# A change to a kernel

A Trainium2 kernel in Tile for eight cores. Each change is traced through the code before it is run; then its result is given, and at the end why.

## The inputs

From the reference program:

~~~python
D_MODEL = 1024
BATCH = 1
SEQ = 512
DEPTH = 2
HEAD_DIM = 64
SC_WIDTH = 512
SC_TAPS = 3
DA_HEADS = 8
DA_WIDTH = DA_HEADS * HEAD_DIM
DA_PAIRS = ((128, 1), (512, 4), (2048, 16))
CC_WIDTH = 512
CC_TAPS = 31
SB_HEADS = 8
SB_WIDTH = SB_HEADS * HEAD_DIM
BLOCK_Q = 128
D_FF = 2816
FFN_TAPS = 3
REL_BUCKETS = 32
REL_MAX_DIST = 2048
EPS = 1e-6
N_EVEN = (DEPTH + 1) // 2
N_ODD = DEPTH // 2
EVEN_IN = 3 * SC_WIDTH + 3 * DA_WIDTH
EVEN_MIX = SC_WIDTH + DA_WIDTH
ODD_IN = 2 * CC_WIDTH + 3 * SB_WIDTH
ODD_MIX = CC_WIDTH + SB_WIDTH
kernel_name = "hybrid_shortconv_dilated_conformer_stickbreak"
_drawn_inputs = setup_float32
def setup_float32(seed: int = 0) -> dict:
    key = jax.random.key(0)
    ks = jax.random.split(key, 20)
    nrm = lambda k, shape, scale: jax.random.normal(k, shape, jnp.float32) * scale
    return {
        "x": nrm(ks[0], (BATCH, SEQ, D_MODEL), 1.0),
        "norm_g": 1.0 + nrm(ks[1], (DEPTH, 4, D_MODEL), 0.05),
        "rel_bias": nrm(ks[2], (REL_BUCKETS, DA_HEADS), 0.5),
        "w_in_even": nrm(ks[3], (N_EVEN, D_MODEL, EVEN_IN), D_MODEL ** -0.5),
        "w_out_even": nrm(ks[4], (N_EVEN, EVEN_MIX, D_MODEL), EVEN_MIX ** -0.5),
        "w_sc": nrm(ks[5], (N_EVEN, SC_TAPS, SC_WIDTH), SC_TAPS ** -0.5),
        "w_in_odd": nrm(ks[6], (N_ODD, D_MODEL, ODD_IN), D_MODEL ** -0.5),
        "w_out_odd": nrm(ks[7], (N_ODD, ODD_MIX, D_MODEL), ODD_MIX ** -0.5),
        "w_cc": nrm(ks[8], (N_ODD, CC_TAPS, CC_WIDTH), CC_TAPS ** -0.5),
        "b_cc": nrm(ks[9], (N_ODD, CC_WIDTH), 0.02),
        "ln_cc_g": 1.0 + nrm(ks[10], (N_ODD, CC_WIDTH), 0.05),
        "ln_cc_b": nrm(ks[11], (N_ODD, CC_WIDTH), 0.02),
        "w_up": nrm(ks[12], (DEPTH, D_MODEL, 2 * D_FF), D_MODEL ** -0.5),
        "w_ffn_conv": nrm(ks[13], (DEPTH, FFN_TAPS, D_FF), FFN_TAPS ** -0.5),
        "b_ffn_conv": nrm(ks[14], (DEPTH, D_FF), 0.02),
        "w_down": nrm(ks[15], (DEPTH, D_FF, D_MODEL), D_FF ** -0.5),
    }
def setup_float32(seed=0):
    import zlib
    import numpy as np
    out = dict(_drawn_inputs(seed))
    spreads = {}
    factors = {'b_cc': 3.66, 'ln_cc_b': 7.483, 'b_ffn_conv': 3.616}
    for name, (base, spread) in spreads.items():
        noise = np.random.default_rng([zlib.crc32(name.encode()), seed]).standard_normal(out[name].shape)
        drawn = base * np.exp(spread * noise) if base else spread * noise
        out[name] = __import__('jax').numpy.asarray(drawn.astype(out[name].dtype))
    for name, factor in factors.items():
        out[name] = (out[name] * factor).astype(out[name].dtype)
    return out
def setup_inputs():
    return {k: jnp.asarray(v).astype(jnp.bfloat16) for k, v in setup_float32(0).items()}
~~~

## The kernel

This version passes the check below. Parts that the changes do not touch are left out, as marked.

~~~python
import math
import ml_dtypes
import numpy as np
import concourse.bass as bass
import concourse.tile as tile
from concourse import masks, mybir
BF = mybir.dt.bfloat16
F32 = mybir.dt.float32
ACT = mybir.ActivationFunctionType
ALU = mybir.AluOpType
AX = mybir.AxisListType
GROUPS = [list(range(8))]
P = 128
S = 512
RW = 64
EPS = 1e-6
NEG = -1e30
WT = (128, 128, 96)
# ... lines 19 to 28 left out
def _bias_table():
    d = 511 - np.arange(640)
    dd = np.maximum(d, 1).astype(np.float32)
    large = 16 + (np.log(dd / np.float32(16)) / np.float32(math.log(128)) * np.float32(16)).astype(np.int32)
    large = np.minimum(large, 31)
    b = np.where(d < 16, d, large)
    cnt = (d <= 128).astype(int) + (d % 4 == 0) + (d % 16 == 0)
    ok = (d >= 0) & (cnt > 0)
    t = np.zeros((34, 640), np.float32)
    for x in range(640):
        if ok[x]:
            t[b[x], x] = 1.0
            hi = np.float32(ml_dtypes.bfloat16(math.log(cnt[x])))
            t[32, x] = hi
            t[33, x] = math.log(cnt[x]) - hi
        else:
            t[32, x] = NEG
    return t.astype(ml_dtypes.bfloat16)
def kernel(tc: tile.TileContext, ins: dict, outs: list) -> None:
    nc = tc.nc
    V, A, G, T, SY = nc.vector, nc.scalar, nc.gpsimd, nc.tensor, nc.sync
    x_in = ins["x"][0]
    out = outs[0][0]
    pid = SY.partition_id()
    def gate(dma, after):
        tc.add_manual_dep(
            dma.ins,
            after.ins.name,
            mybir.DependencyInfo(mybir.DependencyClass.Sync, mybir.DependencyReason.DATA),
            reason="gate",
        )
    with tc.manual_schedule(), tc.sbuf_pool(name="cst", bufs=1) as cst, tc.sbuf_pool(name="wk", bufs=1) as wk, tc.sbuf_pool(
        name="wbig", bufs=4
# ... lines 62 to 274 stand in the diff
        rtile("ev", [P, 8, RW])
        for l in range(2):
            for t in range(3):
                rtile(f"f{l}{t}", [P, 8, RW])
        for b in range(3):
            for q in range(3):
                rtile(f"h{b}{q}", [P, 8, 4 if q == 2 else 2, RW])
        rtile("cc", [RW, 8, RW])
        ydr = cst.tile([P, 8, RW], BF, name="r_yd")
# ... lines 284 to 290 stand in the diff
                cc.wait_inc(semof[n], inc, acquire=[rap(n)])
            def gather(n, src, pat):
                inc = cc.remote_dma_broadcast_einops(rap(n), src, remote_sem=semof[n], repeat=pat)
# ... lines 294 to 305 stand in the diff
            def biasmm(a):
                N = (a + 1) * P
                sps[a] = ps(acc)
                for h in range(2):
                    T.matmul(sps[a][:, :N], lhsT=flip[:], rhs=Wt[:, h, P * (3 - a) :], start=h == 0, stop=False, skip_group_check=True)
# ... lines 311 to 318 stand in the diff
            A.activation(qT[64:128], pT[0][64:128], ACT.Copy, scale=0.125)
            gb = wk.tile([RW, S], F32, name="gb", tag="f", bufs=4)
            A.activation(gb[:], pT[0][0:64], ACT.Copy)
            pt = ps(aux, (RW, 3), BF)
            T.transpose(pt[:], rowsS[:], ident[0:3, 0:3])
            colS = wk.tile([RW, 3], F32, name="colS")
            V.tensor_copy(colS[:], pt[:])
            dsc = cst.tile([RW, 3, RW], BF, name="dsc")
            for t in range(3):
                V.tensor_scalar(out=dsc[:, t], in0=ident[0:64, 0:64], scalar1=colS[:, t : t + 1], scalar2=None, op0=ALU.mult)
            biasmm(3)
            biasmm(2)
            qk(3, False)
            qk(2, False)
# ... lines 333 to 339 stand in the diff
            early_cm.__exit__(None, None, None)
            ysE = wk.tile([P, 8, RW], BF, name="ysE")
            den = wk.tile([P, 4], F32, name="den")
            nmx = wk.tile([P, 4], F32, name="nmx")
            rdn = wk.tile([P, 4], F32, name="rdn")
            prs = {}
            up = wk.tile([RW, 2 + S], BF, name="up")
            for a in QO:
                N = (a + 1) * P
                V.reduce_max(nmx[:, a : a + 1], sps[a][:, :N], axis=AX.X, negate=True)
                prs[a] = wk.tile([P, S], BF, name="pr", bufs=4)
                A.activation(prs[a][:, :N], sps[a][:, :N], ACT.Exp, bias=nmx[:, a : a + 1], accum_out=den[:, a : a + 1])
            A.activation(vT[64:128], pT[2][64:128], ACT.Copy)
            V.memset(up[:, 0:2], 0.0)
            vr = wk.tile([P, 4, RW], BF, name="vr")
            pv = ps(aux, (P, 4, RW), BF)
            oT = ps(aux)
            def pnorm(a):
                N = (a + 1) * P
                V.reciprocal(rdn[:, a : a + 1], den[:, a : a + 1])
                V.tensor_scalar(out=prs[a][:, :N], in0=prs[a][:, :N], scalar1=rdn[:, a : a + 1], scalar2=None, op0=ALU.mult)
            pps, pts = {}, {}
            def ptrans(a, pr):
                pps[a] = ps(acc, (P, 4, P), BF)
                for b in range(a + 1):
                    T.transpose(pps[a][:, b], pr[:, b * P : (b + 1) * P], ident[:])
            def pevac(a, eng):
                pts[a] = wk.tile([P, 4, P], BF, name="pTs", bufs=4)
                if eng is A:
                    A.activation(pts[a][:, : a + 1], pps[a][:, : a + 1], ACT.Copy)
                else:
                    V.tensor_copy(pts[a][:, : a + 1], pps[a][:, : a + 1])
            def pv_mm(a, oT, vr):
                for b in range(a + 1):
                    T.matmul(oT[64:128, a * P : a * P + P], lhsT=vr[:, b], rhs=pts[a][:, b], start=b == 0, stop=b == a, skip_group_check=True)
# ... lines 375 to 378 left out
            for b in range(4):
                T.transpose(pv[:, b], vT[64:128, b * P : (b + 1) * P], ident[64:128, 64:128])
# ... lines 381 to 383 left out
            V.tensor_tensor(up[:, 2:], pT[2][0:64], gc[:], op=ALU.mult)
            V.tensor_copy(vr[:], pv[:])
            pevac(0, V)
            cps = ps(acc)
            for t in range(3):
                T.matmul(cps[0:64, :], lhsT=dsc[:, t], rhs=up[:, t : t + S], start=t == 0, stop=t == 2)
            V.tensor_tensor(ysE[0:64].rearrange("p s f -> p (s f)"), cps[0:64, :], gb[:], op=ALU.mult)
            pv_mm(3, oT, vr)
            for a in (2, 1, 0):
                pv_mm(a, oT, vr)
            A.activation(ysE[64:128].rearrange("p s f -> p (s f)"), oT[64:128, :], ACT.Copy)
# ... lines 395 to 413 stand in the diff
                A.activation(sq[:], xT[:], ACT.Square, accum_out=sx[:])
                xxc["s"] = sx
# ... lines 416 to 424 stand in the diff
                for o, c0, n in ((0, 256, 64), (128, 320, 32)):
                    for h in range(2):
                        eng.tensor_copy(wab[:, :, o + h * n : o + h * n + n], wup[l][:, :, h * 352 + c0 : h * 352 + c0 + n])
# ... lines 428 to 436 stand in the diff
                n = {0: 0, 1: 0}
                tot = sum(len(it) * len(cs) for it, cs in groups) // 2
                for items, cs in groups:
                    for l, w in items:
                        for c in cs:
                            for h in range(2):
                                c0 = h * 512 + c * 256
                                T.matmul(mix[c][h * 64 : h * 64 + 64, 0:256], lhsT=l, rhs=w[:, c0 : c0 + 256], start=n[c] == 0, stop=n[c] == tot - 1, skip_group_check=True)
                            n[c] += 1
                return mix
            def root(sp):
                sdv = wk.tile([P, 1], F32, name="sd", bufs=4)
                A.activation(sdv[:], sp, ACT.Sqrt, bias=epst[:])
                rsv = wk.tile([P, 1], F32, name="rs", bufs=4)
                V.reciprocal(rsv[:], sdv[:])
                return rsv
            CS = (slice(0, 256), slice(256, 512))
            def norm_res(mix, j, b, nxt_act):
                last = b is None
                wz = ps(acc)
                sq = wk.tile([P, S], BF, name="nsq", bufs=1)
                ssv = wk.tile([P, 2], F32, name="ssv", bufs=2)
                st = wk.tile([P, 2, 2], F32, name="st", bufs=2)
                tg = wk.tile([P, S], F32, name="tg", tag="f", bufs=4)
                tx = wk.tile([P, 256], BF, name="tx")
                tgg = wk.tile([P, S], BF, name="tgg")
# ... lines 463 to 471 stand in the diff
                    A.activation(sq[:, CS[c]], tg[:, CS[c]], ACT.Square, accum_out=st[:, 0, c : c + 1])
                A.activation(sq[:, CS[0]], mix[0][:, 0:256], ACT.Square, accum_out=ssv[:, 0:1])
                scale(0)
                if not last:
                    xdot(0)
                A.activation(sq[:, CS[1]], mix[1][:, 0:256], ACT.Square, accum_out=ssv[:, 1:2])
                for c in range(2):
                    T.matmul(sp1[:], lhsT=pair[:], rhs=ssv[:, c : c + 1], start=c == 0, stop=c == 1)
                if not last:
                    tsq(0)
                scale(1)
                if not last:
                    xdot(1)
                rsv = root(sp1[:])
                if last:
                    xf = []
                    for h in range(2):
                        xf.append(late.tile([P, 256], BF, name=f"xf{h}"))
                        V.scalar_tensor_tensor(out=xf[h][:], in0=tg[:, CS[h]], scalar=rsv[:], in1=xT[:, CS[h]], op0=ALU.mult, op1=ALU.add)
                    return xf
                tsq(1)
                warm(wz, 3)
                w1 = wk.tile([P, 6], F32, name="w1", bufs=2)
                xg = wk.tile([P, S], BF, name="xg")
                def newx(c):
                    V.scalar_tensor_tensor(out=xg[:, CS[c]], in0=tgg[:, CS[c]], scalar=rsv[:], in1=xgp[:, CS[c]], op0=ALU.mult, op1=ALU.add)
                V.scalar_tensor_tensor(out=w1[:, 1:3], in0=st[:, 0], scalar=rsv[:], in1=st[:, 1], op0=ALU.mult, op1=ALU.add, accum_out=w1[:, 3:4])
                T.matmul(sp2[:], lhsT=pair[:], rhs=w1[:, 3:4], start=True, stop=True)
                newx(0)
                newx(1)
# ... lines 502 to 544 stand in the diff
                G.tensor_tensor(dcc[sl], ident[sl, sl].unsqueeze(1).to_broadcast([64, 16, RW]), colB[sl, 27:43].unsqueeze(2).to_broadcast([64, 16, RW]), op=ALU.mult)
            def ffn(l, b):
                w = wup[l]
                names = ("A", "B", "g0", "g1", "u0", "u1")
# ... lines 549 to 555 stand in the diff
                        elif n == "B":
                            for h in range(2):
                                T.matmul(tl[n][h * 64 : h * 64 + 64, 0:256], lhsT=wab[:, k, 128:192], rhs=r[:, h * 4 : h * 4 + 4], **kw)
                        else:
                            c0 = (352 if n[0] == "u" else 0) + int(n[1]) * P
                            T.matmul(tl[n][:], lhsT=w[:, k, c0 : c0 + P], rhs=r, **kw)
                def tap(t, i, sl=slice(0, P)):
                    return colB[sl, t * 6 + l * 3 + i : t * 6 + l * 3 + i + 1]
                def bias(t, sl=slice(0, P)):
                    return colB[sl, 18 + 2 * t + l : 19 + 2 * t + l]
                for ks in KP[:2]:
                    for n in names[:4]:
                        mm(n, ks)
                if l == 0:
                    xx_mm()
                    xx_fin()
                gp = wk.tile([96, 2 + S], BF, name="gp", bufs=1)
                V.memset(gp[:, 0:2], 0.0)
                mm("A", KP[2])
                A.activation(gp[0:64, 2:], tl["A"][0:64], ACT.Copy)
                mm("B", KP[2])
                A.activation(gp[64:96, 2:258], tl["B"][0:32, 0:256], ACT.Copy)
                A.activation(gp[64:96, 258:], tl["B"][64:96, 0:256], ACT.Copy)
                cv2 = late.tile([P, S], F32, name="r", bufs=4)[0:96]
                s96 = slice(0, 96)
# ... lines 581 to 595 left out
                def conv(t):
# ... lines 597 to 601 left out
                    sl = wk.tile([P, S], F32, name="sl", tag="f", bufs=4)
                    A.activation(sl[:], cv[:], ACT.Silu, bias=bias(t))
                    return sl
                def fin_t(t, sl):
                    at = wk.tile([P, 8, RW], BF, name="at", bufs=3)
                    V.tensor_tensor(at[:].rearrange("p s f -> p (s f)"), tl[f"u{t}"][:], sl[:], op=ALU.mult)
                    a2a(f"f{l}{t}", at[:])
                for k in KP:
                    mm("u0", k)
                sl0 = conv(0)
                for k in KP:
                    mm("u1", k)
                s64, s32 = slice(0, 64), slice(64, 96)
                sx = wk.tile([P, S], F32, name="sl", tag="f", bufs=4)
                sy = wk.tile([P, 256], F32, name="sy", tag="f", bufs=4)
                A.activation(sx[64:128], cv2[0:64], ACT.Silu, bias=bias(2, s64))
                sl1 = conv(1)
                A.activation(sy[32:64], cv2[64:96, 0:256], ACT.Silu, bias=bias(2, s32))
                A.activation(sy[96:128], cv2[64:96, 256:], ACT.Silu, bias=bias(2, s32))
                at = wk.tile([P, 8, RW], BF, name="at", bufs=3)
                V.tensor_tensor(at[0:64].rearrange("p s f -> p (s f)"), tl["A"][64:128], sx[64:128], op=ALU.mult)
                preload(ACT.Sqrt)
                fin_t(1, sl1)
                for h in range(2):
                    c = slice(32 + h * 64, 64 + h * 64)
                    V.tensor_tensor(at[64:96, h * 4 : h * 4 + 4].rearrange("p s f -> p (s f)"), tl["B"][c, 0:256], sy[c], op=ALU.mult)
                a2a(f"f{l}2", at[0:96])
                gx = tock()
                wd = wdn[l]
                its = [[(recv[f"f{l}{t}"][0 : WT[t], r], wd[t][0 : WT[t], r]) for r in range(8)] for t in range(3)]
# ... lines 632 to 637 stand in the diff
            for j, pos in ((0, 0), (1, 1), (2, 2), (3, 3), (4, 4)):
                fi.append(lambda j=j, pos=pos: SY.dma_start(out=wio[:, :, pos], in_=wsrc[:, :, j, bass.ds(pid, 1), :].rearrange("p k r c -> p k (r c)")))
            wout1, fw = load_wout(ins["w_out_odd"][0])
            wup[1], fu = load_up(1)
            wdn[1], fd = load_down(1)
            issue(fi + fw[0:1], gf)
            gh = norm_res(mix, 3, 1, ACT.Sigmoid)
            set_xx()
            issue(fw[1:] + fu[0:3], gh)
            G2 = late.tile([P, S + 30], BF, name="G2")
            V.memset(G2[0:64, 0:30], 0.0)
            V.memset(G2[64:128, 0:29], 0.0)
            V.memset(G2[64:128, 541:542], 0.0)
            pO = [ps(acc) for _ in range(2)]
            pV = ps(acc)
# ... lines 653 to 662 stand in the diff
            V.tensor_copy(G2[64:128, 29:541], G2[0:64, 30:542])
            A.activation(qT[64:128], pO[1][0:64], ACT.Copy, scale=0.125)
            A.activation(kT[64:128], pO[1][64:128], ACT.Copy)
            ysC = late.tile([RW, 8, RW], BF, name="ysC")
            ysD = late.tile([P, 8, RW], BF, name="ysD")
            sps = {}
            for a in QO:
                sps[a] = ps(acc)
            cps = ps(acc)
            def conv_cc(i0, i1):
                for i in range(i0, i1):
                    for h in range(2):
                        T.matmul(cps[h * 64 : h * 64 + 64, 0:256], lhsT=dcc[:, i], rhs=G2[:, 2 * i + h * 256 : 2 * i + h * 256 + 256], start=i == 0, stop=i == 15, skip_group_check=True)
# ... lines 676 to 681 left out
            xx_mm()
            mixO = [ps(aux)]
            warm(mixO[0], 6)
# ... lines 685 to 777 left out
            mix = rowproj([(odit, (0,)), (odit, (1,))], mixO)
            gh = norm_res(mix, 5, 2, ACT.Silu)
            issue(fd[4:], gh)
            mix, _ = ffn(1, 2)
            xf = norm_res(mix, 7, None, None)
        fin = wbig.tile([P, 2, 8, 512], BF, tag="big", name="fin")
        with tc.collective(replica_groups=GROUPS, shared_outs=[fin[:, h, :, 0:256] for h in range(2)], sems=2) as c2:
            for h in range(2):
                inc = c2.remote_dma_broadcast_einops(fin[:, h, :, 0:256], xf[h][:], remote_sem=c2.sems[h], repeat="R p f -> S p R f")
                c2.wait_inc(c2.sems[h], inc, acquire=[fin[:, h, :, 0:256]])
# ... lines 788 to 795 left out
~~~

## The check

Each version is built for the chip and then run in the instruction-level simulator with its race detector on. The run must end, and the outputs must be finite and agree with the reference within bounds. A version can fail by a data race, a semaphore race, a deadlock, NaN or inf, wrong values, a read of memory that it has not written, or a refusal by the build. The simulator fills memory that was never written with NaN and refuses most reads of bytes that still belong to an earlier tile. Tile gives a tile its slot at its first write; tiles of one tag take their slots in the order in which the code first writes them, while other ready work may be reordered; a deadlock over slots is found when the kernel is built.

## Change 1, to the kernel above

~~~diff
--- before.py
+++ after.py
@@ -62,213 +62,6 @@
     ) as wbig, tc.psum_pool(name="acc", bufs=6) as acc, tc.psum_pool(name="aux", bufs=2) as aux:
         def ps(pool, shape=(P, S), dt=F32):
             return pool.tile(list(shape), dt, tag="b", name="psb")
-        early_cm = tc.sbuf_pool(name="early", bufs=1)
-        early = early_cm.__enter__()
-        xt = []
-        for i in range(4):
-            t = early.tile([P, 1024], BF, name=f"x{i}")
-            SY.dma_start(out=t[:], in_=x_in[i * P : (i + 1) * P, :])
-            xt.append(t)
-        rb34 = early.tile([34, 1], BF, name="rb34")
-        V.memset(rb34[:], 1.0)
-        zer = cst.tile([P, S], BF, name="zer")
-        V.memset(zer[:], 0.0)
-        epst = cst.tile([P, 1], F32, name="epst")
-        V.memset(epst[:], EPS)
-        scr = cst.tile([P, 1], F32, name="scr")
-        gsc = cst.tile([1, 1], BF, name="gsc")
-        avg = cst.tile([RW, RW], BF, name="avg")
-        V.memset(avg[:], 1.0 / 512)
-        rowsS = early.tile([3, RW], BF, name="rowsS")
-        rowsB = early.tile([P, P], BF, name="rowsB")
-        V.memset(rowsB[:], 0.0)
-        G.dma_start(out=rb34[0:32, :], in_=ins["rel_bias"][:, :])
-        oh = early.tile([34, 640], BF, name="oh")
-        tab = nc.inline_tensor(_bias_table(), name="biastab")
-        G.dma_start(out=oh[:], in_=tab[:])
-        rowsA = early.tile([8, P], BF, name="rowsA")
-        G.dma_start(out=rowsA[:], in_=ins["norm_g"][0, 0].rearrange("(n p) -> n p", p=P))
-        def preload(f):
-            A.activation(scr[:], epst[:], f)
-        preload(ACT.Sqrt)
-        wie = early.tile([P, 8, 3, 2, RW], BF, name="wie")
-        wsrc = ins["w_in_even"][0].rearrange("(k p) (h m r c) -> p k h m r c", p=P, h=2, m=3, r=8)
-        for m in (1, 0, 2):
-            for h in (1, 0):
-                SY.dma_start(out=wie[:, :, m, h, :], in_=wsrc[:, :, h, m, bass.ds(pid, 1), :].rearrange("p k r c -> p k (r c)"))
-        ident = cst.tile([P, P], BF, name="ident")
-        masks.make_identity(nc, ident[:])
-        flip = cst.tile([P, P], BF, name="flip")
-        G.memset(flip[:], 0.0)
-        G.affine_select(out=flip[:], in_=flip[:], compare_op=ALU.not_equal, fill=1.0, base=-127, pattern=[[1, P]], channel_multiplier=1)
-        wf = ins["w_ffn_conv"]
-        bf_ = ins["b_ffn_conv"]
-        wcc = ins["w_cc"][0]
-        rowl = [
-            (rowsS[:], ins["w_sc"][0]),
-            (rowsB[0:6, :], wf[:, :, 0:128].rearrange("l t c -> (l t) c")),
-            (rowsB[6:12, :], wf[:, :, 128:256].rearrange("l t c -> (l t) c")),
-            (rowsB[12:18, 0:96], wf[:, :, 256:352].rearrange("l t c -> (l t) c")),
-            (rowsB[27:42, :].rearrange("i (b c) -> i b c", b=2), wcc[0:30, :].rearrange("(i b) c -> i b c", b=2)),
-            (rowsB[42:43, 0:64], wcc[30:31, :]),
-        ]
-        for t in range(3):
-            rowl.append((rowsB[18 + 2 * t : 20 + 2 * t, 0 : WT[t]], bf_[:, t * 128 : t * 128 + WT[t]]))
-        for h in range(2):
-            rowl.append((rowsB[43:44, h * 64 : h * 64 + 64], ins["b_cc"][:, :]))
-        rowl.append((rowsB[44:52, 0:64], ins["ln_cc_g"][0].rearrange("(r c) -> r c", c=64)))
-        rowl.append((rowsB[52:60, 0:64], ins["ln_cc_b"][0].rearrange("(r c) -> r c", c=64)))
-        for o_, i_ in rowl[:6]:
-            G.dma_start(out=o_, in_=i_)
-        def warm(tl, n):
-            for _ in range(n):
-                T.matmul(tl[:, 0:S], lhsT=zer[:, 0:P], rhs=zer[:], start=True, stop=True, skip_group_check=True)
-        wz = ps(aux)
-        warm(wz, 9)
-        gc0 = early.tile([P, 8], BF, name="gc0")
-        bp = ps(aux, (P, 5))
-        bh = early.tile([P, 10], BF, name="bh")
-        bvh = early.tile([10, P], BF, name="bvh")
-        bdr = nc.dram_tensor("bias_rows", [2, 640], BF, kind="Internal")
-        def bias_mm():
-            for c in range(5):
-                T.matmul(bp[:, c : c + 1], lhsT=oh[:, c * P : c * P + P], rhs=rb34[:], start=True, stop=True)
-        def bias_split():
-            V.tensor_copy(bh[:, 0:5], bp[:])
-            V.tensor_sub(bh[:, 5:10], bp[:], bh[:, 0:5])
-        def bias_row():
-            pt = ps(aux, (P, P), BF)
-            T.transpose(pt[0:10], bh[:], ident[:])
-            pg = ps(acc, (P, 8), BF)
-            T.transpose(pg[:], rowsA[:], ident[0:8, 0:8])
-            return pt, pg
-        def bias_out(pt, pg):
-            V.tensor_copy(bvh[:], pt[0:10])
-            V.tensor_copy(gc0[:], pg[:])
-            SY.dma_start(out=bdr.rearrange("h (c p) -> (h c) p", p=P), in_=bvh[:])
-        hT = early.tile([P, 8, S], BF, name="hT")
-        ss = early.tile([P, 4], F32, name="xss")
-        sd = early.tile([P, 4], F32, name="xsd")
-        rs = early.tile([P, 4], F32, name="xrs")
-        xns, pts = {}, {}
-        def square(i):
-            if i == 1:
-                sq = early.tile([P, 1024], BF, name="xn", bufs=3)
-                V.scalar_tensor_tensor(out=sq[:], in0=xt[i][:], scalar=1.0, in1=xt[i][:], op0=ALU.mult, op1=ALU.mult, accum_out=ss[:, i : i + 1])
-            else:
-                sq = early.tile([P, 1024], BF, name="xsq")
-                A.activation(sq[:], xt[i][:], ACT.Square, accum_out=ss[:, i : i + 1])
-        def root(i):
-            A.activation(sd[:, i : i + 1], ss[:, i : i + 1], ACT.Sqrt, bias=epst[:], scale=1.0 / 1024)
-        def xnorm(i):
-            V.reciprocal(rs[:, i : i + 1], sd[:, i : i + 1])
-            xns[i] = early.tile([P, 1024], BF, name="xn", bufs=3)
-            V.tensor_scalar(out=xns[i][:], in0=xt[i][:], scalar1=rs[:, i : i + 1], scalar2=None, op0=ALU.mult)
-        def xtrans(i):
-            pts[i] = ps(acc, (P, 8, P), BF)
-            for k in range(8):
-                T.transpose(pts[i][:, k], xns[i][:, k * P : (k + 1) * P], ident[:])
-        def fold(m, eng, k0=0, k1=8):
-            w = wie[:, k0:k1, m].rearrange("p k h c -> p k (h c)")
-            eng.tensor_tensor(w, w, gc0[:, k0:k1].unsqueeze(2).to_broadcast([P, k1 - k0, P]), op=ALU.mult)
-        square(0)
-        root(0)
-        square(1)
-        bias_mm()
-        square(2)
-        root(1)
-        root(2)
-        square(3)
-        root(3)
-        xnorm(0)
-        xtrans(0)
-        bias_split()
-        bt = bias_row()
-        warm(wz, 1)
-        xnorm(1)
-        xtrans(1)
-        bias_out(*bt)
-        warm(wz, 1)
-        xnorm(2)
-        xtrans(2)
-        warm(wz, 1)
-        xnorm(3)
-        xtrans(3)
-        warm(wz, 2)
-        V.tensor_copy(hT[:, :, 0:P], pts[0][:])
-        A.activation(hT[:, :, P : 2 * P], pts[1][:], ACT.Copy)
-        fold(1, G)
-        A.activation(hT[:, :, 2 * P : 3 * P], pts[2][:], ACT.Copy)
-        V.tensor_copy(hT[:, :, 3 * P :], pts[3][:])
-        preload(ACT.Exp)
-        fold(0, V)
-        for o_, i_ in rowl[6:]:
-            G.dma_start(out=o_, in_=i_)
-        fold(2, G)
-        xo_b = early.tile([P, S], BF, name="xo_b")
-        for h in range(2):
-            SY.dma_start(out=xo_b[h * 64 : h * 64 + 64, :], in_=x_in[bass.ds(pid * RW, RW), h * 512 : h * 512 + 512])
-        MK = cst.tile([P, S], BF, name="MK")
-        G.memset(MK[:], 0.0)
-        G.affine_select(out=MK[:], in_=MK[:], compare_op=ALU.is_gt, fill=1.0, base=384, pattern=[[-1, S]], channel_multiplier=1)
-        xT = cst.tile([P, S], F32, name="xT")
-        G.tensor_copy(xT[:], xo_b[:])
-        def load_wout(w):
-            t = wbig.tile([P, 8, 1024], BF, tag="big", name="wout")
-            src = w.rearrange("(h r p) n -> h p r n", h=2, p=64)
-            return t, [
-                (lambda h=h, q=q: SY.dma_start(out=t[h * 64 : h * 64 + 64, q * 4 : q * 4 + 4], in_=src[h, :, q * 4 : q * 4 + 4]))
-                for q in range(2)
-                for h in range(2)
-            ]
-        def load_up(l):
-            t = cst.tile([P, 8, 704], BF, name=f"wup{l}")
-            src = ins["w_up"][l].rearrange("(k p) n -> p k n", p=P)
-            return t, [
-                (
-                    lambda h=h, q=q: SY.dma_start(
-                        out=t[:, q * 4 : q * 4 + 4, h * 352 : h * 352 + 352],
-                        in_=src[:, q * 4 : q * 4 + 4, bass.ds(pid * 352 + h * 2816, 352)],
-                    )
-                )
-                for q in range(2)
-                for h in range(2)
-            ]
-        def load_down(l):
-            src = ins["w_down"][l].rearrange("(r c) n -> c r n", c=352)
-            ts, fs = [], []
-            for t in range(3):
-                w = wbig.tile([P, 8, 1024], BF, tag="big", name="wdn")
-                for q in range(4):
-                    fs.append(
-                        lambda w=w, t=t, q=q: SY.dma_start(
-                            out=w[0 : WT[t], q * 2 : q * 2 + 2], in_=src[t * 128 : t * 128 + WT[t], q * 2 : q * 2 + 2]
-                        )
-                    )
-                ts.append(w)
-            return ts, fs
-        def issue(fs, after=None):
-            for i, f in enumerate(fs):
-                d = f()
-                if after is not None:
-                    gate(d, after)
-        def tock():
-            return G.memset(gsc[:], 0.0)
-        wout0, fs = load_wout(ins["w_out_even"][0])
-        issue(fs[0:1])
-        Wt = cst.tile([P, 2, S], BF, name="Wt")
-        for h in range(2):
-            SY.dma_start(out=Wt[:, h], in_=bass.AP(tensor=bdr, offset=h * 640, ap=[[1, P], [1, S]]))
-        issue(fs[1:])
-        gbc = cst.tile([P, 7, S], BF, name="gbc")
-        for h in range(2):
-            SY.dma_start(
-                out=gbc[h * 64 : h * 64 + 64],
-                in_=bass.AP(tensor=ins["norm_g"], offset=1024 + h * 512, ap=[[0, 64], [1024, 7], [1, S]]),
-            )
-        wup = [None, None]
-        wup[0], fs = load_up(0)
-        issue(fs)
         recv = {}
         def rtile(name, shape):
             recv[name] = cst.tile(shape, BF, name="r_" + name)
@@ -284,7 +77,9 @@
         recv["yd"] = ydr
         def rap(n):
             return recv[n][64:128] if n == "yd" else (recv[n][0:96] if n[0] == "f" and n[-1] == "2" else recv[n][:])
-        with tc.collective(replica_groups=GROUPS, shared_outs=[rap(n) for n in recv], sems=len(recv)) as cc:
+        for q in range(3):
+            recv[f"i{q}"] = recv[f"h2{q}"]
+        with tc.collective(replica_groups=GROUPS, shared_outs=[rap(n) for n in recv if n[0] != "i"], sems=len(recv)) as cc:
             semof = {n: cc.sems[i] for i, n in enumerate(recv)}
             def a2a(n, src):
                 inc = cc.remote_dma_broadcast_einops(rap(n), src, remote_sem=semof[n], rearrange="R p S f -> S p R f")
@@ -294,12 +89,208 @@
                 cc.wait_inc(semof[n], inc, acquire=[rap(n)])
             def bcn(ap, n=8):
                 return ap.unsqueeze(1).to_broadcast([ap.shape[0], n, RW])
+            early_cm = tc.sbuf_pool(name="early", bufs=1)
+            early = early_cm.__enter__()
+            xo_b = early.tile([P, S], BF, name="xo_b")
+            for h in range(2):
+                SY.dma_start(out=xo_b[h * 64 : h * 64 + 64, :], in_=x_in[bass.ds(pid * RW, RW), h * 512 : h * 512 + 512])
+            gr = early.tile([16, S], BF, name="gr")
+            A.dma_start(out=gr[:], in_=ins["norm_g"].rearrange("l j (h n) -> (l j h) n", h=2))
+            rb34 = early.tile([34, 1], BF, name="rb34")
+            V.memset(rb34[:], 1.0)
+            zer = cst.tile([P, S], BF, name="zer")
+            V.memset(zer[:], 0.0)
+            epst = cst.tile([P, 1], F32, name="epst")
+            V.memset(epst[:], EPS)
+            scr = cst.tile([P, 1], F32, name="scr")
+            gsc = cst.tile([1, 1], BF, name="gsc")
+            A.dma_start(out=rb34[0:32, :], in_=ins["rel_bias"][:, :])
+            oh = early.tile([34, 640], BF, name="oh")
+            tab = nc.inline_tensor(_bias_table(), name="biastab")
+            A.dma_start(out=oh[:], in_=tab[:])
+            def preload(f):
+                A.activation(scr[:], epst[:], f)
+            preload(ACT.Sqrt)
+            wie = early.tile([P, 8, 3, 2, RW], BF, name="wie")
+            wsrc = ins["w_in_even"][0].rearrange("(k p) (h m r c) -> p k h m r c", p=P, h=2, m=3, r=8)
+            def load_in(m, h):
+                return SY.dma_start(out=wie[:, :, m, h, :], in_=wsrc[:, :, h, m, bass.ds(pid, 1), :].rearrange("p k r c -> p k (r c)"))
+            for m in (1, 0):
+                for h in (1, 0):
+                    load_in(m, h)
+            ident = cst.tile([P, P], BF, name="ident")
+            masks.make_identity(nc, ident[:])
+            selg = early.tile([16, 8, 2, RW], BF, name="selg")
+            G.memset(selg[:], 0.0)
+            G.affine_select(out=selg[:], in_=selg[:], compare_op=ALU.not_equal, fill=1.0, base=0, pattern=[[-2, 8], [-1, 2], [0, RW]], channel_multiplier=1)
+            flip = cst.tile([P, P], BF, name="flip")
+            G.memset(flip[:], 0.0)
+            G.affine_select(out=flip[:], in_=flip[:], compare_op=ALU.not_equal, fill=1.0, base=-127, pattern=[[1, P]], channel_multiplier=1)
+            pair = cst.tile([P, P], F32, name="pair")
+            for a in range(2):
+                for b in range(2):
+                    V.tensor_scalar(out=pair[a * 64 : a * 64 + 64, b * 64 : b * 64 + 64], in0=ident[a * 64 : a * 64 + 64, a * 64 : a * 64 + 64], scalar1=1.0 / 1024, scalar2=None, op0=ALU.mult)
+            avg = cst.tile([RW, RW], BF, name="avg")
+            V.memset(avg[:], 1.0 / 512)
+            rowsS = early.tile([3, RW], BF, name="rowsS")
+            rowsB = early.tile([P, P], BF, name="rowsB")
+            V.memset(rowsB[:], 0.0)
+            def warm(tl, n):
+                for _ in range(n):
+                    T.matmul(tl[:, 0:S], lhsT=zer[:, 0:P], rhs=zer[:], start=True, stop=True, skip_group_check=True)
+            wz = ps(acc)
+            warm(wz, 4)
+            gbc = cst.tile([P, 8, S], BF, name="gbc")
+            def gain(j, eng):
+                pg = ps(aux)
+                T.matmul(pg[:], lhsT=selg[:, j].rearrange("p h r -> p (h r)"), rhs=gr[:], start=True, stop=True)
+                if eng is A:
+                    A.activation(gbc[:, j], pg[:], ACT.Copy)
+                else:
+                    V.tensor_copy(gbc[:, j], pg[:])
+            sx0 = early.tile([P, 1], F32, name="sx0")
+            sq0 = early.tile([P, S], BF, name="sq0")
+            A.activation(sq0[:], xo_b[:], ACT.Square, accum_out=sx0[:])
+            gain(0, V)
+            xg0 = early.tile([P, S], BF, name="xg0")
+            V.tensor_tensor(xg0[:], xo_b[:], gbc[:, 0], op=ALU.mult)
+            xxc = {}
+            xxc["p"] = spx = ps(acc, (P, 1))
+            T.matmul(spx[:], lhsT=pair[:], rhs=sx0[:], start=True, stop=True)
+            sd0 = early.tile([P, 2], F32, name="sd0")
+            A.activation(sd0[:, 0:1], spx[:], ACT.Sqrt, bias=epst[:])
+            V.reciprocal(sd0[:, 1:2], sd0[:, 0:1])
+            warm(wz, 2)
+            def send(b, src, rs):
+                hh = wk.tile([P, S], BF, name="hh")
+                hs = wk.tile([P, 4, 2, RW], BF, name="hs", bufs=1)
+                pth = []
+                for q in range(3):
+                    j0, j1 = q, (q + 1 if q < 2 else 4)
+                    c = slice(j0 * P, j1 * P)
+                    V.tensor_scalar(out=hh[:, c], in0=src[:, c], scalar1=rs, scalar2=None, op0=ALU.mult)
+                    pt = ps(acc, (P, j1 - j0, P), BF)
+                    pth.append(pt)
+                    for j2 in range(j0, j1):
+                        T.transpose(pt[:, j2 - j0], hh[:, j2 * P : j2 * P + P], ident[:])
+                for q in range(3):
+                    j0, j1 = q, (q + 1 if q < 2 else 4)
+                    dst = hs[:, j0:j1].rearrange("p j h f -> p (j h f)")
+                    sc = pth[q][:].rearrange("p a f -> p (a f)")
+                    if q == 1:
+                        A.activation(dst, sc, ACT.Copy)
+                    else:
+                        V.tensor_copy(dst, sc)
+                    gather(f"{b}{q}", hs[:, j0:j1].rearrange("p j h f -> p (j h) f"), "R p k f -> S p R k f")
+                return tock()
+            def tock():
+                return G.memset(gsc[:], 0.0)
+            gi = send("i", xg0, sd0[:, 1:2])
+            bp = ps(aux, (P, 5))
+            bh = early.tile([P, 10], BF, name="bh")
+            bvh = early.tile([10, P], BF, name="bvh")
+            bdr = nc.dram_tensor("bias_rows", [2, 640], BF, kind="Internal")
+            for c in range(5):
+                T.matmul(bp[:, c : c + 1], lhsT=oh[:, c * P : c * P + P], rhs=rb34[:], start=True, stop=True)
+            V.tensor_copy(bh[:, 0:5], bp[:])
+            V.tensor_sub(bh[:, 5:10], bp[:], bh[:, 0:5])
+            pt = ps(aux, (P, P), BF)
+            T.transpose(pt[0:10], bh[:], ident[:])
+            V.tensor_copy(bvh[:], pt[0:10])
+            SY.dma_start(out=bdr.rearrange("h (c p) -> (h c) p", p=P), in_=bvh[:])
+            xT = cst.tile([P, S], F32, name="xT")
+            V.tensor_copy(xT[:], xo_b[:])
+            def xx_fin():
+                xxc["b"] = wk.tile([P, 1], F32, name="xxb", bufs=2)
+                V.tensor_scalar(out=xxc["b"][:], in0=xxc["p"][:], scalar1=EPS, scalar2=None, op0=ALU.add)
+            xx_fin()
+            for j in range(1, 8):
+                gain(j, A if j % 2 else V)
+            preload(ACT.Exp)
+            wf = ins["w_ffn_conv"]
+            bf_ = ins["b_ffn_conv"]
+            wcc = ins["w_cc"][0]
+            rowl = [
+                (rowsS[:], ins["w_sc"][0]),
+                (rowsB[0:6, :], wf[:, :, 0:128].rearrange("l t c -> (l t) c")),
+                (rowsB[6:12, :], wf[:, :, 128:256].rearrange("l t c -> (l t) c")),
+                (rowsB[12:18, 0:96], wf[:, :, 256:352].rearrange("l t c -> (l t) c")),
+                (rowsB[27:42, :].rearrange("i (b c) -> i b c", b=2), wcc[0:30, :].rearrange("(i b) c -> i b c", b=2)),
+                (rowsB[42:43, 0:64], wcc[30:31, :]),
+            ]
+            for t in range(3):
+                rowl.append((rowsB[18 + 2 * t : 20 + 2 * t, 0 : WT[t]], bf_[:, t * 128 : t * 128 + WT[t]]))
+            for h in range(2):
+                rowl.append((rowsB[43:44, h * 64 : h * 64 + 64], ins["b_cc"][:, :]))
+            rowl.append((rowsB[44:52, 0:64], ins["ln_cc_g"][0].rearrange("(r c) -> r c", c=64)))
+            rowl.append((rowsB[52:60, 0:64], ins["ln_cc_b"][0].rearrange("(r c) -> r c", c=64)))
+            for o_, i_ in rowl:
+                G.dma_start(out=o_, in_=i_)
+            MK = cst.tile([P, S], BF, name="MK")
+            G.memset(MK[:], 0.0)
+            G.affine_select(out=MK[:], in_=MK[:], compare_op=ALU.is_gt, fill=1.0, base=384, pattern=[[-1, S]], channel_multiplier=1)
+            def load_wout(w):
+                t = wbig.tile([P, 8, 1024], BF, tag="big", name="wout")
+                src = w.rearrange("(h r p) n -> h p r n", h=2, p=64)
+                return t, [
+                    (lambda h=h, q=q: SY.dma_start(out=t[h * 64 : h * 64 + 64, q * 4 : q * 4 + 4], in_=src[h, :, q * 4 : q * 4 + 4]))
+                    for q in range(2)
+                    for h in range(2)
+                ]
+            def load_up(l):
+                t = cst.tile([P, 8, 704], BF, name=f"wup{l}")
+                src = ins["w_up"][l].rearrange("(k p) n -> p k n", p=P)
+                return t, [
+                    (
+                        lambda h=h, q=q: SY.dma_start(
+                            out=t[:, q * 4 : q * 4 + 4, h * 352 : h * 352 + 352],
+                            in_=src[:, q * 4 : q * 4 + 4, bass.ds(pid * 352 + h * 2816, 352)],
+                        )
+                    )
+                    for q in range(2)
+                    for h in range(2)
+                ]
+            def load_down(l):
+                src = ins["w_down"][l].rearrange("(r c) n -> c r n", c=352)
+                ts, fs = [], []
+                for t in range(3):
+                    w = wbig.tile([P, 8, 1024], BF, tag="big", name="wdn")
+                    for q in range(4):
+                        fs.append(
+                            lambda w=w, t=t, q=q: SY.dma_start(
+                                out=w[0 : WT[t], q * 2 : q * 2 + 2], in_=src[t * 128 : t * 128 + WT[t], q * 2 : q * 2 + 2]
+                            )
+                        )
+                    ts.append(w)
+                return ts, fs
+            def issue(fs, after=None):
+                for i, f in enumerate(fs):
+                    d = f()
+                    if after is not None:
+                        gate(d, after)
+            for h in (1, 0):
+                gate(load_in(2, h), gi)
+            Wt = cst.tile([P, 2, S], BF, name="Wt")
+            for h in range(2):
+                gate(SY.dma_start(out=Wt[:, h], in_=bass.AP(tensor=bdr, offset=h * 640, ap=[[1, P], [1, S]])), gi)
+            wout0, fs = load_wout(ins["w_out_even"][0])
+            issue(fs, gi)
+            wup = [None, None]
+            wup[0], fu0 = load_up(0)
+            issue(fu0[0:1], gi)
+            def hrhs(b, k):
+                h, j = k // 4, k % 4
+                q = min(j, 2)
+                return recv[f"{b}{q}"][:, :, (j - q) * 2 + h, :]
+            KP = ((0, 4), (1, 5), (2, 6, 3, 7))
             QO = (3, 2, 1, 0)
             pT = [ps(acc) for _ in range(3)]
             sps = {}
-            def inproj(m):
-                for k in range(8):
-                    T.matmul(pT[m][:], lhsT=wie[:, k, m].rearrange("p h c -> p (h c)"), rhs=hT[:, k, :], start=k == 0, stop=k == 7, skip_group_check=True)
+            def inproj(ms):
+                for ks in KP:
+                    for m in ms:
+                        for k in ks:
+                            T.matmul(pT[m][:], lhsT=wie[:, k, m].rearrange("p h c -> p (h c)"), rhs=hrhs("i", k), start=k == 0, stop=k == 7, skip_group_check=True)
             qT = wk.tile([P, S], BF, name="qT")
             kT = wk.tile([P, S], BF, name="kT")
             vT = wk.tile([P, S], BF, name="vT")
@@ -311,8 +302,7 @@
             def qk(a, start):
                 N = (a + 1) * P
                 T.matmul(sps[a][:, :N], lhsT=qT[64:128, a * P : (a + 1) * P], rhs=kT[64:128, :N], start=start, stop=True, skip_group_check=True)
-            inproj(1)
-            inproj(0)
+            inproj((1, 0))
             V.tensor_copy(kT[64:128], pT[1][64:128])
             gc = wk.tile([RW, S], F32, name="gc", tag="f", bufs=4)
             A.activation(gc[:], pT[1][0:64], ACT.Copy)
@@ -333,7 +323,7 @@
             for a in (1, 0):
                 biasmm(a)
                 qk(a, False)
-            inproj(2)
+            inproj((2,))
             colB = cst.tile([P, 64], F32, name="colB")
             pt = ps(aux, (P, P), BF)
             T.transpose(pt[:], rowsB[:], ident[:])
@@ -395,19 +385,14 @@
             a2a("ev", ysE[:])
             ge = tock()
             V.tensor_copy(colB[:], pt[:, 0:64])
-            pair = cst.tile([P, P], F32, name="pair")
-            for a in range(2):
-                for b in range(2):
-                    G.tensor_scalar(out=pair[a * 64 : a * 64 + 64, b * 64 : b * 64 + 64], in0=ident[a * 64 : a * 64 + 64, a * 64 : a * 64 + 64], scalar1=1.0 / 1024, scalar2=None, op0=ALU.mult)
             late_cm = tc.sbuf_pool(name="late", bufs=1, reuse_waits="tile")
             late = late_cm.__enter__()
             wdn = [None, None]
             wdn[0], fd = load_down(0)
-            issue(fd[0:4], ge)
+            issue(fu0[1:] + fd[0:2], ge)
             xgp = cst.tile([P, S], BF, name="xgp")
             def set_xg(j):
-                G.tensor_tensor(xgp[:], xT[:], gbc[:, j], op=ALU.mult)
-            xxc = {}
+                G.tensor_tensor(xgp[:], xT[:], gbc[:, j + 1], op=ALU.mult)
             def set_xx():
                 sq = wk.tile([P, S], BF, name="nsq", bufs=1)
                 sx = wk.tile([P, 1], F32, name="sx", bufs=2)
@@ -416,9 +401,6 @@
             def xx_mm():
                 xxc["p"] = sp = ps(aux, (P, 1))
                 T.matmul(sp[:], lhsT=pair[:], rhs=xxc["s"][:], start=True, stop=True)
-            def xx_fin():
-                xxc["b"] = wk.tile([P, 1], F32, name="xxb", bufs=2)
-                V.tensor_scalar(out=xxc["b"][:], in0=xxc["p"][:], scalar1=EPS, scalar2=None, op0=ALU.add)
             set_xg(1)
             wab = cst.tile([P, 8, 192], BF, name="wab")
             def pack(l, eng):
@@ -428,9 +410,6 @@
             pack(0, V)
             mixE = [ps(aux) for _ in range(2)]
             warm(mixE[0], 4)
-            set_xx()
-            xx_mm()
-            xx_fin()
             preload(ACT.Sqrt)
             warm(mixE[0], 2)
             def rowproj(groups, mix):
@@ -463,9 +442,9 @@
                 sp1 = ps(acc, (P, 1))
                 sp2 = ps(acc, (P, 1))
                 def scale(c):
-                    V.tensor_tensor(tg[:, CS[c]], mix[c][:, 0:256], gbc[:, j - 1, CS[c]], op=ALU.mult)
+                    V.tensor_tensor(tg[:, CS[c]], mix[c][:, 0:256], gbc[:, j, CS[c]], op=ALU.mult)
                     if not last:
-                        G.tensor_tensor(tgg[:, CS[c]], tg[:, CS[c]], gbc[:, j, CS[c]], op=ALU.mult)
+                        G.tensor_tensor(tgg[:, CS[c]], tg[:, CS[c]], gbc[:, j + 1, CS[c]], op=ALU.mult)
                 def xdot(c):
                     V.scalar_tensor_tensor(out=tx[:], in0=tg[:, CS[c]], scalar=2.0, in1=xT[:, CS[c]], op0=ALU.mult, op1=ALU.mult, accum_out=st[:, 1, c : c + 1])
                 def tsq(c):
@@ -502,43 +481,18 @@
                 A.activation(w1[:, 4:5], sp2[:], ACT.Sqrt, bias=xxc["b"][:], scale=rsv[:])
                 V.reciprocal(w1[:, 5:6], w1[:, 4:5])
                 warm(wz, 3)
-                hh = wk.tile([P, S], BF, name="hh")
-                hs = wk.tile([P, 4, 2, RW], BF, name="hs", bufs=1)
-                pth = []
-                for q in range(3):
-                    j0, j1 = q, (q + 1 if q < 2 else 4)
-                    c = slice(j0 * P, j1 * P)
-                    V.tensor_scalar(out=hh[:, c], in0=xg[:, c], scalar1=w1[:, 5:6], scalar2=None, op0=ALU.mult)
-                    pt = ps(acc, (P, j1 - j0, P), BF)
-                    pth.append(pt)
-                    for j2 in range(j0, j1):
-                        T.transpose(pt[:, j2 - j0], hh[:, j2 * P : j2 * P + P], ident[:])
-                for q in range(3):
-                    j0, j1 = q, (q + 1 if q < 2 else 4)
-                    dst = hs[:, j0:j1].rearrange("p j h f -> p (j h f)")
-                    src = pth[q][:].rearrange("p a f -> p (a f)")
-                    if q == 1:
-                        A.activation(dst, src, ACT.Copy)
-                    else:
-                        V.tensor_copy(dst, src)
-                    gather(f"h{b}{q}", hs[:, j0:j1].rearrange("p j h f -> p (j h) f"), "R p k f -> S p R k f")
-                gt = tock()
+                gt = send(f"h{b}", xg, w1[:, 5:6])
                 V.scalar_tensor_tensor(out=xT[:], in0=tg[:], scalar=rsv[:], in1=xT[:], op0=ALU.mult, op1=ALU.add)
                 warm(wz, 9)
                 preload(nxt_act)
                 if j < 5:
                     set_xg(j + 2)
                 return gt
-            def hrhs(b, k):
-                h, j = k // 4, k % 4
-                q = min(j, 2)
-                return recv[f"h{b}{q}"][:, :, (j - q) * 2 + h, :]
-            KP = ((0, 4), (1, 5), (2, 6, 3, 7))
             evit = [(recv["ev"][:, r], wout0[:, r]) for r in range(8)]
             mix = rowproj([(evit, (0,)), (evit, (1,))], mixE)
             gh = norm_res(mix, 1, 0, ACT.Silu)
             set_xx()
-            issue(fd[4:], gh)
+            issue(fd[2:10], gh)
             dcc = cst.tile([P, 16, RW], BF, name="dcc")
             for h in range(2):
                 sl = slice(h * 64, h * 64 + 64)
@@ -549,7 +503,7 @@
                 tl = {n: ps(acc) for n in names}
                 def mm(n, ks):
                     for k in ks:
-                        r = hrhs(b, k)
+                        r = hrhs(f"h{b}", k)
                         kw = dict(start=k == 0, stop=k == 7, skip_group_check=True)
                         if n == "A":
                             T.matmul(tl[n][:], lhsT=wab[:, k, 0:128], rhs=r, **kw)
@@ -632,6 +586,7 @@
                 mix = rowproj([(its[0], (0, 1)), (its[1], (0, 1)), (its[2], (0,)), (its[2], (1,))], [ps(aux) for _ in range(2)])
                 return mix, gx
             mix, gf = ffn(0, 0)
+            issue(fd[10:], gf)
             wio = late.tile([P, 8, 5, RW], BF, name="wio")
             wsrc = ins["w_in_odd"][0].rearrange("(k p) (j r c) -> p k j r c", p=P, j=5, r=8)
             fi = []
@@ -653,10 +608,10 @@
             for ks in KP:
                 for m in range(2):
                     for k in ks:
-                        T.matmul(pO[m][:], lhsT=wio[:, k, 2 * m : 2 * m + 2].rearrange("p h c -> p (h c)"), rhs=hrhs(1, k), start=k == 0, stop=k == 7, skip_group_check=True)
+                        T.matmul(pO[m][:], lhsT=wio[:, k, 2 * m : 2 * m + 2].rearrange("p h c -> p (h c)"), rhs=hrhs("h1", k), start=k == 0, stop=k == 7, skip_group_check=True)
                 for k in ks:
                     for h in range(2):
-                        T.matmul(pV[h * 64 : h * 64 + 64, 0:256], lhsT=wio[:, k, 4], rhs=hrhs(1, k)[:, h * 4 : h * 4 + 4], start=k == 0, stop=k == 7, skip_group_check=True)
+                        T.matmul(pV[h * 64 : h * 64 + 64, 0:256], lhsT=wio[:, k, 4], rhs=hrhs("h1", k)[:, h * 4 : h * 4 + 4], start=k == 0, stop=k == 7, skip_group_check=True)
             sg = late.tile([RW, S], F32, name="sg", bufs=1)
             A.activation(sg[:], pO[0][64:128], ACT.Sigmoid)
             V.tensor_tensor(G2[0:64, 30:542], pO[0][0:64], sg[:], op=ALU.mult)
~~~

### Trace

1. The diff, hunk by hunk:
- Hunk 1 drops the old prologue: full `x` loads, `hT`, `gc0`, `fold`, and the 7-row `gbc` loaded by broadcast DMA.
- Hunk 2 aliases `recv["i0".."i2"]` to `recv["h20".."h22"]`, keeps the aliases out of `shared_outs`, and makes `sems=len(recv)` three larger.
- Hunk 3 puts a new prologue inside the collective: `xo_b`, `gr`, `selg`, `pair`, `gain`, an 8-row `gbc`, `send`, `xx_fin`, regated weight loads, `hrhs`, `KP`, and an `inproj` that reads the gathered rows.
- Hunks 4 and 5 change the calls of `inproj`.
- Hunk 6 removes the old `pair`, issues `fu0[1:] + fd[0:2]`, and shifts `set_xg` by one.
- Hunks 7 and 8 remove the moved `xx_fin` and the first `set_xx`/`xx_mm`/`xx_fin`.
- Hunk 9 shifts the `gbc` indices.
- Hunk 10 replaces the inline transposes and gathers with `send`, and changes `issue(fd[4:], gh)` to `issue(fd[2:10], gh)`.
- Hunks 11 and 13 change the prefix passed to `hrhs`.
- Hunk 12 adds `issue(fd[10:], gf)` after `ffn(0, 0)`.

2. Gains. `gr` has rows (l j h), so row 2J+h holds half h of gain J. `selg` selects p - 2j - h == 0, so partition h*64+r of `gain(j)` receives row 2j+h. For j=0 these are rows 0 and 1; for j=3, rows 6 and 7; for j=7, rows 14 and 15. K is 16 and the output is 512 fp32 columns, exactly one bank. The old `gbc` began at offset 1024, so old index i was gain i+1. The new uses `gbc[:, j + 1]` in `set_xg` and `tgg`, and `gbc[:, j, CS[c]]` in `scale`, match. At j=7 index 7 exists, because the tile is `[P, 8, S]`.

3. First normalization. `sx0` sums 512 squares per partition. `pair` adds the two half-rows and divides by 1024. `sd0[:, 0:1]` is the root with `bias=epst[:]`, and `sd0[:, 1:2]` its reciprocal. The scalar operand is `[P,1]` fp32, which VectorE accepts. `pair` is written from `ident` before the matmul reads it. `xx_fin` adds EPS to the same `spx`, giving the value the removed `set_xx` chain would have formed from `xT`, which is a copy of `xo_b`. This closes.

4. PSUM slots. `acc` takes `wz`, `spx` and the three `pt` tiles of `send`: five of six. `wz` ends at `warm(wz, 2)` and `spx` at `xx_fin()`, neither of which depends on a later `acc` tile. `pT[1]` and `pT[0]` can follow. In `aux`, `pg`, `bp` and `pt` each finish with a VectorE or ScalarE read; `bp` is last read at `V.tensor_sub`. No slot cycle appears.

5. Layout of the gathered input. `hs` holds (j, h, f), where transposing `hh[:, j2*128:...]` gives partition n of column block j and free index h*64+row. `hrhs("i", k)` with k=5 gives h=1, j=1, q=1, index 1: feature block 512+128 = 640 = 5*128. With k=7: h=1, j=3, q=2, index 3, features 896 onward. `wie` uses `(k p)`, so k=7 also starts at 896. The accumulation order in `KP` starts at k=0 and ends at k=7. Correct.

6. Does aliasing `i` and `h2` race? A peer writes `h2` on this core only from `norm_res(mix, 5, 2, ...)`. That peer must first have received this core's `ev` block. `ysE` in that block depends on `up`, hence on `pT[2]`, the last projection reading `i`; the first two projections feed the same result through scores and gates. So this core's reads precede its `ev` send, which precedes the peer's `h2` write. The counters are distinct, since `semof` enumerates all of `recv`. `rap("i2")` takes the full tile because its first letter is not f. The suspicion closes on that data chain.

7. `send` gathers one q at a time, with each send preceding its wait. All cores run the same order, and `hs` depends only on local x, gains and `pair`. The gate `gi` is a GpSimd memset that depends on no SP load after it. `load_in(2, h)` is gated on it and runs before `inproj((2,))`. No cycle is visible.

8. `wup[0]`: `fu0[0:1]` is issued after `gi` and `fu0[1:]` after `ge`. `pack(0, V)` and `ffn(0, 0)` follow in the code. All four pieces are written before being read. Closed.

9. `wdn[0]`: `load_down` appends q inside t, so entry 4*t+q writes `w[0 : WT[t], q * 2 : q * 2 + 2]` of tile t. Entries 0 to 3 are tile 0, 4 to 7 tile 1, 8 to 11 tile 2. Hunk 6 issues 0 and 1. Hunk 10 issues 2 to 9, completing tiles 0 and 1 and writing tile 2 at r = 0..3. Entries 10 and 11 remain: tile 2, r = 4:6 and 6:8, partitions 0:96.

10. Who reads tile 2 at r = 4..7? Inside `ffn`, `its` is built from `wd[t][0 : WT[t], r]` with `for r in range(8)`, and `wd = wdn[l]`. Then `rowproj([... (its[2], (0,)), (its[2], (1,))], ...)` runs before `return mix, gx`. `rowproj` issues `T.matmul(..., rhs=w[:, c0 : c0 + 256], ...)` for each item. The call with l=0 is `mix, gf = ffn(0, 0)`, and only the next line is `issue(fd[10:], gf)`. The f() calls that create entries 10 and 11 therefore come after those matmuls in the code.

11. Could dependency tracking put those loads first? Tile records the earlier matmul read and the later DMA write as write-after-read, so it orders the write after the read. The lambdas create the DMA only when called, and the gate to `gf` adds only a further wait. No left-out line can issue them sooner without `issue` running twice, and the printed slices cover 0 to 11 exactly once.

12. What do the bytes hold? `wbig` has four slots: `wout0` takes one and the three layer-0 `wdn` tiles take the other three. No earlier big tile is printed, so the slots are fresh. Tile 2 already has its slot from entry 8, so the read finds an address. For r=4, 96 partitions by 2048 bytes have never been written; the same holds for r=5, 6 and 7. The simulator holds NaN there, and the check names a read of unwritten memory as a failure.

13. The layer-1 `fd` is rebound only after hunk 12, so it is unaffected. `gbc` adds 1 KiB while the early pool loses `xt` and `hT`; no space refusal is evident from the printed lines.

14. Ranking: the read in step 10 is certain on every schedule and is met in the first FFN's down projection, after prologue and collective steps that close. NaN would follow in `mix`, but the unwritten read comes before it. The forecast is a failure by reading memory never written.

Verdict before the run: it reads memory that it has not written, or goes out of bounds (chance of passing: 3 in 100).

### Result

The version read memory that it had not written, or went out of bounds.

~~~text
concourse.bass_interp.WorkerFailure: Worker process crashed during simulation: 1 (exit code 1), 2 (exit code 1), 3 (exit code 1), 4 (exit code 1), 5 (exit code 1), 6 (exit code 1), 7 (exit code 1), 8 (exit code 1)
Worker 1 raised RuntimeError: Attempt to read data for sbuf tensor wdn_444 (id: 79) accessed memory that's uninitialized
(The other workers' errors are in this exception's `raised`, and on stderr.)
~~~

## Trying a fix

Step 10 found it: `wdn_444` in the message is likely tile 2 of the layer-0 `wdn`, whose entries 10 and 11 `issue(fd[10:], gf)` creates after `ffn(0, 0)`. A repair must issue both before that call, so hunk 10's slice is widened.

~~~diff
--- before.py
+++ after.py
@@ -493,5 +493,5 @@
             gh = norm_res(mix, 1, 0, ACT.Silu)
             set_xx()
-            issue(fd[2:10], gh)
+            issue(fd[2:], gh)
             dcc = cst.tile([P, 16, RW], BF, name="dcc")
             for h in range(2):
@@ -587,5 +587,4 @@
                 return mix, gx
             mix, gf = ffn(0, 0)
-            issue(fd[10:], gf)
             wio = late.tile([P, 8, 5, RW], BF, name="wio")
             wsrc = ins["w_in_odd"][0].rearrange("(k p) (j r c) -> p k j r c", p=P, j=5, r=8)
~~~

All twelve entries of the layer-0 `fd` are now created before the down projection, each once, so its matmuls wait for tile 2 at r = 4..7. The slot of tile 2 was already taken by entry 8, so no space or slot count moves. The gate `gh` already serves entries 2 to 9. What remains is a fault hidden behind the first, such as the alias of `i` and `h2` or wrong values from the new prologue; both trace clean. Chance of passing: 85 in 100.

The patched version passed the check.

The run confirms that with entries 10 and 11 traced ahead the check passes; the patched version was not run on a chip. The patch cures the fault and gives up the gate of these two loads on `gf`. "A repair must issue both before that call" is too strong: any place traced before `rowproj` inside `ffn` would serve. The aliasing and the new prologue pass with the rest, not proven alone.

## Why change 1 failed

The rule, from the code and the run: a producer must be traced before its consumer, since Tile can only order a later write behind an earlier read. The earlier kernel met it with `fd[0:4]` and `fd[4:]`, both issued before `ffn(0, 0)`. By the code, a chip would multiply by whatever the unwritten bytes held, so it is harmed too; not run.

The trace in hindsight. Step 10 decided it; steps 9 and 12 supply the arithmetic and hold, and step 11 rightly excludes the rescue by dependency tracking. The patched version keeps the `i`/`h2` aliasing of step 6, the gain indices of step 2 and the PSUM use of step 4, so those closings survive the check in the simulator; on a chip they are not run.

To carry over. When a change moves slices of a list of weight loads later, map each entry to the rows it writes and confirm that every `issue` stands, in program order, before the matmuls that read those rows.
